# A change to a kernel

A Trainium2 kernel in raw Bass for eight cores. Each change is traced through the code before it is run; then its result is given, and at the end why.

## The inputs

From the reference program:

~~~python
D_MODEL = 1024
BATCH = 8
SEQ = 2048
DEPTH = 2
DEC_BATCH = 32
DEC_SEQ = 32
PAST_LEN = 1024
CHUNK = 64
LEFT_CHUNKS = 8
BAND = (LEFT_CHUNKS + 1) * CHUNK
Q_BLOCK = 128
HEAD_DIM = 64
A_HEADS = D_MODEL // (2 * HEAD_DIM)
B_HEADS = D_MODEL // HEAD_DIM
D_FF = 4 * D_MODEL
REL_CLIP = 128
ROPE_THETA = 10000.0
EPS = 1e-6
NEG_INF = -1e30
N_A = DEPTH // 2
N_B = DEPTH - N_A
def setup_inputs(seed: int = 0) -> dict:
    key = jax.random.key(seed)
    ks = jax.random.split(key, 20)
    f32 = jnp.float32
    lb = min(LEFT_CHUNKS * CHUNK, PAST_LEN)
    def nrm(k, shape, scale):
        return jax.random.normal(k, shape, f32) * scale
    return {
        "x_prompt": nrm(ks[0], (BATCH, SEQ, D_MODEL), 1.0),
        "x_sample": nrm(ks[1], (DEC_BATCH, DEC_SEQ, D_MODEL), 1.0),
        "cache_a_k": nrm(ks[2], (N_A, DEC_BATCH, PAST_LEN, A_HEADS, 2 * HEAD_DIM), 1.0),
        "cache_a_v": nrm(ks[3], (N_A, DEC_BATCH, PAST_LEN, A_HEADS, 2 * HEAD_DIM), 1.0),
        "cache_b_k": nrm(ks[4], (DEC_BATCH, lb, B_HEADS, HEAD_DIM), 1.0),
        "cache_b_v": nrm(ks[5], (DEC_BATCH, lb, B_HEADS, HEAD_DIM), 1.0),
        "g_attn": 1.0 + nrm(ks[6], (DEPTH, D_MODEL), 0.02),
        "w_a_qkv": nrm(ks[7], (N_A, D_MODEL, 3 * D_MODEL), D_MODEL ** -0.5),
        "a_lambda": nrm(ks[8], (N_A, 4, HEAD_DIM), 0.1),
        "a_subln": 1.0 + nrm(ks[9], (N_A, 2 * HEAD_DIM), 0.02),
        "w_a_o": nrm(ks[10], (N_A, D_MODEL, D_MODEL), D_MODEL ** -0.5),
        "g_kv": 1.0 + nrm(ks[11], (D_MODEL,), 0.02),
        "w_kv": nrm(ks[12], (D_MODEL, 2 * D_MODEL), D_MODEL ** -0.5),
        "w_b_q": nrm(ks[13], (N_B, D_MODEL, D_MODEL), D_MODEL ** -0.5),
        "b_rel": nrm(ks[14], (N_B, B_HEADS, 2 * REL_CLIP + 1), 0.5),
        "w_b_o": nrm(ks[15], (N_B, D_MODEL, D_MODEL), D_MODEL ** -0.5),
        "g_mlp": 1.0 + nrm(ks[16], (DEPTH, D_MODEL), 0.02),
        "w_ff1": nrm(ks[17], (DEPTH, D_MODEL, D_FF), D_MODEL ** -0.5),
        "w_ff2": nrm(ks[18], (DEPTH, D_FF, D_MODEL), 0.5 * D_FF ** -0.5),
        "g_final": 1.0 + nrm(ks[19], (D_MODEL,), 0.02),
    }
~~~

## The kernel

This version passes the check below. Parts that the changes do not touch are left out, as marked.

~~~python
import math
from collections import defaultdict
from contextlib import ExitStack
import numpy as np
import concourse.bass as bass
import concourse.mybir as mybir
from concourse.bass_utils import run_bass_kernel_spmd
F32 = mybir.dt.float32
BF16 = mybir.dt.bfloat16
AF = mybir.ActivationFunctionType
ALU = mybir.AluOpType
AX = mybir.AxisListType
D = 1024
SEQ = 2048
NT = 17
NTOK = NT * 128
PAST = 1024
DFF = 4096
EPS = 1e-6
# ... lines 20 to 23 left out
LAM0 = 0.8 - 0.6 * math.exp(-0.3 * 0)
# ... lines 25 to 29 left out
    def __init__(self, sem, step=1):
        self.sem = sem
        self.step = step
        self.total = 0
        self.base = 0
    def up(self):
        self.total += self.step
        return self.sem, self.step
    def at(self, k):
        return self.base + k * self.step
    def next_phase(self):
        self.base = self.total
def prompt_steps(layer):
    steps = []
    for j in range(4):
# ... lines 45 to 51 left out
        for n, kb in enumerate(kbs):
# ... lines 53 to 61 left out
def plan_a0():
# ... lines 63 to 69 left out
    ns, total = len(steps), 8 * 136
    count = 8 * ns
    last = {}
    for g in range(count):
        last[9 * (g // ns) + steps[g % ns]["j"]] = g
    need = {}
# ... lines 76 to 101 stand in the diff
                tau += 1
            elif mm < mark[g]:
                mm += 1
                if mm in ends:
                    pairs[g].append(ends.index(mm))
            else:
                break
    done, turns, turn_of = defaultdict(list), defaultdict(list), {}
    for f, g in last.items():
# ... lines 111 to 117 stand in the diff
(A0_STEPS, A0_NS, A0_G, A0_LAST, A0_MARK, A0_TURN_MARK, A0_TURN_STEP, A0_PAIRS, A0_TURN_AT, A0_DONE, A0_TURNS, A0_TURN_OF) = plan_a0()
A0_NTURN = len(A0_TURN_MARK)
def build_nc():
    nc = bass.Bass("TRN2", target_bir_lowering=False)
    def din(name, shape):
        return nc.dram_tensor(name, list(shape), F32, kind="ExternalInput").ap()
# ... lines 124 to 157 left out
    with ExitStack() as es:
        sigs = []
        def sig(name, step=1):
            s = Sig(es.enter_context(nc.semaphore(name)), step)
            sigs.append(s)
            return s
# ... lines 164 to 166 left out
        def sbuf(stack, name, shape, dt):
            uniq[0] += 1
            return stack.enter_context(nc.sbuf_tensor("%s_%d" % (name, uniq[0]), list(shape), dt))
        def psum(name, shape, dt):
            return es.enter_context(nc.psum_tensor(name, list(shape), dt))
# ... lines 172 to 183 left out
        neglam = sbuf(es, "neglam", [128, 1], F32)
        gsubr = sbuf(es, "gsubr", [128, 128], F32)
        PS_S = [psum("pss0", [128, 2, 512], F32), psum("pss1", [128, 2, 512], F32)]
        PS_O = psum("pso", [128, 4, 512], F32)
# ... lines 188 to 191 left out
        def obank(k):
            return PS_O[:, k, :]
        cs_in, pat_in, lamb_in, gsub_in = dsig("cs_in"), dsig("pat_in"), dsig("lamb_in"), dsig("gsub_in")
        x_in = [dsig("x_in%d" % t) for t in range(NT)]
        ss_clear, sq_done, var_done, root_done, rstd_done = sig("ss_clear"), sig("sq_done"), sig("var_done"), sig("root_done"), sig("rstd_done")
        grow_in, xn_done, xt_done, a_done = dsig("grow_in"), sig("xn_done"), sig("xt_done"), sig("a_done")
        w_in = [dsig("w_in%d" % i) for i in range(4)]
        lam_step, lam_exp = sig("lam_step"), sig("lam_exp")
        q_done, qprod_done, qlow_done, qhigh_done, qt_done, b_done = sig("q_done"), sig("qprod_done"), sig("qlow_done"), sig("qhigh_done"), sig("qt_done"), sig("b_done")
        wkv_in = [dsig("wkv_in0"), dsig("wkv_in1")]
        kv_done, kprod_done, krot_done = sig("kv_done"), sig("kprod_done"), sig("krot_done")
        kst_done, vst_done, k16_done, v_done = sig("kst_done"), sig("vst_done"), sig("k16_done"), sig("v_done")
        ktr_done, kt_done = sig("ktr_done"), sig("kt_done")
        turn_done, turned = sig("turn_done"), sig("turned")
        kout = [dsig("kout%d" % i) for i in range(4)]
        vout = [dsig("vout%d" % i) for i in range(4)]
        zero_done = sig("zero_done")
        qk_done, sb_done, exp_done, diag_done, pv_done = sig("qk_done"), sig("sb_done"), sig("exp_done"), sig("diag_done"), sig("pv_done")
        fin_dve, fin_act, fin_pool, on_done, o_done = sig("fin_dve"), sig("fin_act"), sig("fin_pool"), sig("on_done"), sig("o_done")
        mask_in, g_in, g_done = dsig("mask_in"), dsig("g_in"), sig("g_done")
        ck_in = [dsig("ck_in0"), dsig("ck_in1")]
        cv_in = [dsig("cv_in0"), dsig("cv_in1")]
        ckt_done, ckc_done, sqk_done, ssb_done, sexp_done, spv_done = (
            sig("ckt_done"), sig("ckc_done"), sig("sqk_done"), sig("ssb_done"), sig("sexp_done"), sig("spv_done"))
        proj_done, h_done = sig("proj_done"), sig("h_done")
        w1_in = [dsig("w1_in0"), dsig("w1_in1")]
        w2_in = [dsig("w2_in0"), dsig("w2_in1")]
        up_done, relu_done, h1_done, down_done = sig("up_done"), sig("relu_done"), sig("h1_done"), sig("down_done")
        ext_in, ext_done, rep_out = dsig("ext_in"), sig("ext_done"), dsig("rep_out")
        ys_done = sig("ys_done")
# ... lines 222 to 225 left out
        def act_squares(e, t, junk):
            e.activation(out=junk[:], in_=h[:, t, :], func=AF.Square, accum_out=ss[:, t:t + 1]).then_inc(*sq_done.up())
        def dve_clear_ss(e):
            e.memset(ss[:], 0.0).then_inc(*ss_clear.up())
        def dve_rstd(e):
            e.wait_ge(sq_done.sem, sq_done.at(NT))
            e.tensor_scalar(rstd[:], ss[:], 1.0 / D, EPS, ALU.mult, ALU.add).then_inc(*var_done.up())
            e.wait_ge(root_done.sem, root_done.at(1))
            e.reciprocal(rstd[:], rstd[:]).then_inc(*rstd_done.up())
# ... lines 235 to 237 left out
        def dve_norm_rows(e, xn, grow, k0):
            for t in range(NT):
# ... lines 240 to 242 left out
                e.scalar_tensor_tensor(xn[k % 2][:], h[:, t, :], rstd[:, t:t + 1], grow[:], ALU.mult, ALU.mult).then_inc(*xn_done.up())
# ... lines 244 to 253 left out
        def act_norm_rows(e, k0):
            for t in range(NT):
                k = k0 + t
                e.wait_ge(xt_done.sem, xt_done.at(k + 1))
                e.activation(out=A[:, :, t * 128:(t + 1) * 128], in_=sbank16(k % 2, 0).rearrange("p (k c) -> p k c", k=8),
                             func=AF.Copy).then_inc(*a_done.up())
# ... lines 260 to 263 left out
        def phase_q0(B, grow, xn, junk, Wq, tcq, tsq, qr, lamb, lamt):
            r4 = "p (g c f) -> p g c f"
            with nc.Block() as block:
                @block.sync
                def _(e):
# ... lines 269 to 273 left out
                    e.dma_start(out=gsubr[:], in_=asub_d.partition_broadcast(128)).then_inc(*gsub_in.up())
# ... lines 275 to 292 left out
                def _(e):
# ... lines 294 to 296 left out
                    e.tensor_tensor(lamt[:, 0:64], lamb[:, 0:64], lamb[:, 64:128], ALU.mult).then_inc(*lam_step.up())
                    e.tensor_tensor(lamt[:, 64:128], lamb[:, 128:192], lamb[:, 192:256], ALU.mult).then_inc(*lam_step.up())
                    e.wait_ge(lam_step.sem, lam_step.at(2))
                    e.reduce_sum(lams[:, 0:1], lamt[:, 0:64], AX.X).then_inc(*lam_step.up())
                    e.reduce_sum(lams[:, 1:2], lamt[:, 64:128], AX.X).then_inc(*lam_step.up())
                    e.wait_ge(lam_exp.sem, lam_exp.at(1))
                    e.tensor_tensor(neglam[:], lams[:, 3:4], lams[:, 2:3], ALU.subtract).then_inc(*lam_step.up())
# ... lines 304 to 310 stand in the diff
                    dve_norm_rows(e, xn, grow, 0)
                    e.wait_ge(cs_in.sem, cs_in.at(2))
                    for t in range(NT):
                        pb = t % 2
                        cosb = cs[:, t, 0:32].unsqueeze(1).unsqueeze(1).broadcast_to([128, 16, 2, 32])
                        sinb = cs[:, t, 32:64].unsqueeze(1).unsqueeze(1).broadcast_to([128, 16, 2, 32])
# ... lines 317 to 324 left out
                        e.tensor_tensor(tc, src4, cosb, ALU.mult).then_inc(*qprod_done.up())
                        e.tensor_tensor(ts, src4, sinb, ALU.mult).then_inc(*qprod_done.up())
# ... lines 327 to 329 left out
                        e.tensor_tensor(dst4[:, :, 1, :], tc[:, :, 1, :], ts[:, :, 0, :], ALU.add).then_inc(*qhigh_done.up())
                @block.scalar
                def _(e):
# ... lines 333 to 342 left out
                    for t in range(NT):
                        e.wait_ge(qt_done.sem, qt_done.at(t + 1))
                        e.activation(out=B[:, :, t * 128:(t + 1) * 128],
                                     in_=obank(t % 4).bitcast(BF16).rearrange("p (k c) -> p k c", k=8), func=AF.Copy).then_inc(*b_done.up())
# ... lines 347 to 377 left out
        def phase_q1(B, grow, xn, Wq):
            nq = 8 * len(BLOCKS)
            with nc.Block() as block:
# ... lines 381 to 395 left out
                def _(e):
                    act_norm_rows(e, 0)
                    for n_ in range(nq):
                        c, (c0, n) = n_ // len(BLOCKS), BLOCKS[n_ % len(BLOCKS)]
                        e.wait_ge(q_done.sem, q_done.at(n_ + 1))
                        e.activation(out=B[:, c, c0:c0 + n], in_=obank(n_ % 4)[:, 0:n], func=AF.Copy).then_inc(*b_done.up())
# ... lines 402 to 423 left out
        def pe_kv(e, u, Wkv, k16, KT_unused, free_psum):
# ... lines 425 to 435 left out
            def turn(idx):
                P, c0 = kv_place(idx)
                e.wait_ge(k16_done.sem, k16_done.at(u * NKV + idx + 1))
# ... lines 439 to 446 left out
        def dve_kt(e, u, idx, KT):
            P, c0 = kv_place(idx)
            e.wait_ge(ktr_done.sem, ktr_done.at(u * NKV + idx + 1))
            e.tensor_copy(KT[:, c0:c0 + P], kv_slot(idx)[1].bitcast(BF16)[:, 0:P]).then_inc(*kt_done.up())
        def act_vst(e, u, idx, vstage):
# ... lines 452 to 458 left out
            e.activation(out=vstage[idx % 4][0:P, :], in_=kv_slot(idx)[0][0:P, 128:256], func=AF.Copy).then_inc(*vst_done.up())
        def act_k16(e, u, idx, kstage, k16):
# ... lines 461 to 464 left out
            e.activation(out=k16[idx % 4][0:P, :], in_=kstage[idx % len(kstage)][0:P, :], func=AF.Copy).then_inc(*k16_done.up())
# ... lines 466 to 486 left out
            e.dma_start(out=out_k[r0:r0 + P, u * 128:(u + 1) * 128], in_=kstage[idx % nk][0:P, :]).then_inc(*kout[idx % nk].up())
            e.wait_ge(vst_done.sem, vst_done.at(k + 1))
            e.dma_start(out=out_v[r0:r0 + P, u * 128:(u + 1) * 128], in_=vstage[idx % 4][0:P, :]).then_inc(*vout[idx % 4].up())
        def pool_load_wkv(e, u, Wkv, srcs):
            if u >= 2:
# ... lines 492 to 498 stand in the diff
                return PS_O[:, 2 + q % 2, :]
            def f_turn(tau):
                return PS_O[:, 2 + tau % 2, :].bitcast(BF16)
            with nc.Block() as block:
                @block.sync
                def _(e):
                    for q in range(72):
                        v, k = q // 9, q % 9
                        c0, n = pair_cols(k)
                        e.wait_ge(krot_done.sem, krot_done.at(q + 1))
                        e.dma_start(out=ak_d[c0:c0 + n, v * 128:(v + 1) * 128].rearrange("(i p) d -> p i d", p=128),
                                    in_=KST[q % 2][:, 0:n].rearrange("p (i d) -> p i d", d=128)).then_inc(*kout[q % 2].up())
                        e.wait_ge(vst_done.sem, vst_done.at(q + 1))
                        e.dma_start(out=av_d[c0:c0 + n, v * 128:(v + 1) * 128].rearrange("(i p) d -> p i d", p=128),
                                    in_=VST[q % 2][:, 0:n].rearrange("p (i d) -> p i d", d=128)).then_inc(*vout[q % 2].up())
                    for i in range(2):
                        e.wait_ge(kout[i].sem, kout[i].total)
                        e.wait_ge(vout[i].sem, vout[i].total)
                @block.gpsimd
                def _(e):
                    def load_w(v):
                        if v >= 2:
                            e.wait_ge(kv_done.sem, kv_done.at(9 * (v - 1)))
                        for i in range(2):
                            src = wqkv_d[:, D + i * D + v * 128:D + i * D + (v + 1) * 128]
                            e.dma_start(out=W[v % 2][:, :, i * 128:(i + 1) * 128], in_=src.rearrange("(k p) n -> p k n", p=128)).then_inc(*wkv_in[v % 2].up())
                    def load_cache(u):
                        if u:
                            e.wait_ge(pv_done.sem, pv_done.at(A0_NS * u))
                        e.dma_start(out=CK[:], in_=cakt_d[u]).then_inc(*ck_in[0].up())
                        e.dma_start(out=CV[:], in_=cavx_d[u]).then_inc(*cv_in[0].up())
                    def rotate(q):
                        c0, n = pair_cols(q % 9)
# ... lines 532 to 541 stand in the diff
                        e.wait_ge(vst_done.sem, vst_done.at(q + 1))
# ... lines 543 to 559 stand in the diff
                        for f in A0_DONE[g - 1]:
                            if f % 9 == 8 and f // 9 + 1 < 8:
                                load_cache(f // 9 + 1)
                @block.vector
                def _(e):
                    def products(q):
                        c0, n = pair_cols(q % 9)
                        m, t0 = n // 128, 2 * (q % 9)
                        e.wait_ge(kv_done.sem, kv_done.at(q + 1))
                        if q >= 2:
                            e.wait_ge(krot_done.sem, krot_done.at(q - 1))
                        src = f_kv(q)[:, 0:n].rearrange("p (i g f) -> p i g f", i=m, f=32)
                        cosb = cs[:, t0:t0 + m, 0:32].unsqueeze(2).broadcast_to([128, m, 4, 32])
                        sinb = cs[:, t0:t0 + m, 32:64].unsqueeze(2).broadcast_to([128, m, 4, 32])
                        e.tensor_tensor(TC[q % 2][:, 0:n].rearrange("p (i g f) -> p i g f", i=m, f=32), src, cosb, ALU.mult).then_inc(*kprod_done.up())
                        e.tensor_tensor(TS[q % 2][:, 0:n].rearrange("p (i g f) -> p i g f", i=m, f=32), src, sinb, ALU.mult).then_inc(*kprod_done.up())
                        if q >= 2:
# ... lines 577 to 588 stand in the diff
                            c0, n = pair_cols(tau % 9)
                            ins = e.tensor_copy(KT[tau // 9 % 2][:, c0:c0 + n], f_turn(tau)[:, 0:n])
                        at = 256
                        for f in A0_TURNS[tau]:
                            c0, n = pair_cols(f % 9)
# ... lines 594 to 631 stand in the diff
                    e.memset(half[:], -0.5).then_inc(*zero_done.up())
# ... lines 633 to 651 stand in the diff
                        e.wait_ge(qk_done.sem, qk_done.at(g + 1))
# ... lines 653 to 658 stand in the diff
                    def project(q, i, kc):
                        v, k = q // 9, q % 9
                        if i == 0 and kc == 0:
                            if k == 0:
                                e.wait_ge(wkv_in[v % 2].sem, wkv_in[v % 2].at(2 * (v // 2) + 2))
                            if q >= 2:
# ... lines 665 to 667 left out
                        ins = e.matmul(out, A[:, kc, t * 128:(t + 1) * 128], W[v % 2][:, kc, :].rearrange("p (x d) -> p x d", x=2),
# ... lines 669 to 671 left out
                    def turn(tau):
                        if tau < 72:
                            e.wait_ge(k16_done.sem, k16_done.at(tau + 1))
                            e.wait_ge(vst_done.sem, vst_done.at(tau + 1))
                            c0, n = pair_cols(tau % 9)
                            for i in range(n // 128):
                                ins = e.transpose(f_turn(tau)[:, i * 128:(i + 1) * 128], K16[tau % 2][:, i * 128:(i + 1) * 128], ident[:])
                        else:
                            e.wait_ge(turned.sem, turned.at(tau - 1))
                        at = 256
                        for f in A0_TURNS[tau]:
                            e.wait_ge(on_done.sem, on_done.at(f + 1))
                            for i in range(2 if f % 9 < 8 else 1):
                                ins = e.transpose(f_turn(tau)[:, at:at + 128], ON[f % 4][:, i, :], ident[:])
                                at += 128
                        ins.then_inc(*turn_done.up())
                    def fill(g):
                        while True:
                            tau, m = now["turn"], now["mm"]
# ... lines 691 to 699 left out
                    def scores(g):
                        u, st = g // A0_NS, A0_STEPS[g % A0_NS]
                        s, kt = PS_S[g % 2], KT[u % 2]
                        if st["kind"] == "keys":
# ... lines 704 to 707 left out
                            for b in range(2):
# ... lines 709 to 711 left out
                                for a in range(2):
                                    ins = e.matmul(s[:, a, b * 256:b * 256 + n], kt[64 * a:64 * a + 64, kb * 128:(kb + 1) * 128],
                                                   B[64 * a:64 * a + 64, u, q0:q0 + n], start=True, stop=not st["diag"])
# ... lines 715 to 718 left out
                        elif st["kind"] == "new":
                            e.wait_ge(turned.sem, turned.at(9 * u + 9))
                            e.wait_ge(exp_done.sem, exp_done.at(g - 1))
                            for a in range(2):
                                e.matmul(s[:, a, 0:128], kt[64 * a:64 * a + 64, SEQ:SEQ + 128], B[64 * a:64 * a + 64, u, SEQ:SEQ + 128], start=True, stop=False)
                            for a in range(2):
                                ins = e.matmul(s[:, a, 0:128], mkl[64 * a:64 * a + 64, 1, :], mkr[64 * a:64 * a + 64, 1, :], start=False, stop=True)
                        else:
                            e.wait_ge(ck_in[0].sem, ck_in[0].at(u + 1))
                            e.wait_ge(exp_done.sem, exp_done.at(g - 1))
                            for x in range(2):
                                c0 = SEQ + 32 * (st["i"] + x)
                                for b in range(8):
                                    for a in range(2):
                                        ins = e.matmul(s[:, a, x * 256 + b * 32:x * 256 + b * 32 + 32],
                                                       CK[64 * a:64 * a + 64, st["i"] + x, b * 128:(b + 1) * 128],
                                                       B[64 * a:64 * a + 64, u, c0:c0 + 32], start=True, stop=True)
                        ins.then_inc(*qk_done.up())
                    def values(g):
                        u, st = g // A0_NS, A0_STEPS[g % A0_NS]
# ... lines 739 to 745 stand in the diff
                            for i in range(2):
                                for b in range(2):
                                    if st["diag"] and b > i:
                                        continue
                                    c = b * 256 + (i * 128 if not (st["diag"] and b) else 0)
                                    for a in range(2):
                                        ins = e.matmul(PS_O[:, i, a * 129:a * 129 + 129], pt[:, a, c:c + 128], vx[:, 2 * st["i"] + b, :],
                                                       start=(st["first"] and b == 0 and a == 0), stop=(st["diag"] and b == i), skip_group_check=True)
                        elif st["kind"] == "new":
                            e.wait_ge(v_done.sem, v_done.at(9 * u + 9))
                            for a in range(2):
                                ins = e.matmul(PS_O[:, 0, a * 129:a * 129 + 129], pt[:, a, 0:128], vx[:, 16, :], start=(a == 0), stop=False, skip_group_check=True)
                        else:
                            e.wait_ge(cv_in[0].sem, cv_in[0].at(u + 1))
                            for b in range(8):
                                for a in range(2):
                                    for x in range(2):
                                        s32 = 32 * (st["i"] + x)
                                        ins = e.matmul(PS_O[s32:s32 + 32, 0, a * 129:a * 129 + 129], pt[:, a, x * 256 + b * 32:x * 256 + b * 32 + 32],
                                                       CV[:, st["i"] + x, b, :], start=False, stop=(b == 7), skip_group_check=True)
                        ins.then_inc(*pv_done.up())
                    e.wait_ge(zero_done.sem, zero_done.at(3))
                    for g in range(-5, 0):
                        fill(g)
                    scores(0)
                    scores(1)
                    for g in range(A0_G):
                        if g + 2 < A0_G:
# ... lines 774 to 780 stand in the diff
            layer_now[0] = 1
            steps = prompt_steps(1)
            NS = len(steps)
            sbufs = [PS_S[0][:], PS_S[1][:], PS_O[:, 2:4, :]]
            with nc.Block() as block:
                @block.sync
                def _(e):
# ... lines 788 to 797 left out
                    for i in range(4):
                        if kout[i].total > kout[i].base:
                            e.wait_ge(kout[i].sem, kout[i].total)
                        e.wait_ge(vout[i].sem, vout[i].total)
                @block.gpsimd
                def _(e):
                    def wkv(u):
                        pool_load_wkv(e, u, Wkv, [wkv_d[:, u * 128:(u + 1) * 128], wkv_d[:, D + u * 128:D + (u + 1) * 128]])
                    def load(u, s):
# ... lines 807 to 809 left out
                        e.dma_start(out=CK[s % 2][:], in_=cbk_d[s, :, u * 128:(u + 1) * 128].rearrange("(b p) d -> p b d", p=128)).then_inc(*ck_in[s % 2].up())
                        for a in range(2):
                            vv = cbv_d[s, :, u * 128 + 64 * a:u * 128 + 64 * a + 64].rearrange("(b p) d -> p b d", p=128)
                            e.dma_start(out=CV[s % 2][:, :, a, 64 * a:64 * a + 64], in_=vv).then_inc(*cv_in[s % 2].up())
                    e.memset(V[:], 0.0).then_inc(*zero_done.up())
                    e.memset(Vs[:], 0.0).then_inc(*zero_done.up())
                    for i in range(2):
                        e.memset(CV[i][:], 0.0).then_inc(*zero_done.up())
# ... lines 818 to 820 left out
                    for u in range(8):
                        e.wait_ge(g_in.sem, g_in.at(2 * u + 2))
                        e.tensor_tensor(G[:], G[:], Mk[:].unsqueeze(1).broadcast_to([128, 2, GW]), ALU.add).then_inc(*g_done.up())
# ... lines 824 to 836 left out
                def _(e):
                    def bias(u, n):
# ... lines 839 to 848 left out
                        e.scalar_tensor_tensor(SB[n % 2][:, :, c0:c1], sbufs[n % 3][:, :, c0:c1], 0.125,
                                               G[:, :, u0 + c0:u0 + c1], ALU.mult, ALU.add).then_inc(*sb_done.up())
                    def finish(u, j):
# ... lines 852 to 854 left out
                        if f:
                            e.wait_ge(o_done.sem, o_done.at(f))
                        e.tensor_copy(T5[:, 0:n], obank(0)[:, 0:n]).then_inc(*fin_dve.up())
                        e.wait_ge(fin_act.sem, fin_act.at(2 * f + 2))
                        e.wait_ge(fin_dve.sem, fin_dve.at(f + 1))
                        e.tensor_tensor(B[:, u, col0:col0 + n], T5[:, 0:n], T1[0][:, 0:n], ALU.mult).then_inc(*o_done.up())
                    def sample_bias(u, s):
# ... lines 862 to 867 left out
                        for a in range(2):
                            bS, sb_ = sbank(s % 2, 1 - a), SB[s % 2]
                            gs = G[:, a, 128:640].rearrange("p (s x) -> p s x", x=128)[:, :, 0:32]
                            e.scalar_tensor_tensor(sb_[:, a, 0:128].rearrange("p (s x) -> p s x", x=32),
                                                   bS[:, 0:128].rearrange("p (s x) -> p s x", x=32), 0.125, gs,
                                                   ALU.mult, ALU.add).then_inc(*ssb_done.up())
                            e.scalar_tensor_tensor(sb_[0:32, a, 256:288], bS[0:32, 256:288], 0.125, G[0:32, a, 0:32],
                                                   ALU.mult, ALU.add).then_inc(*ssb_done.up())
                    for u in range(8):
# ... lines 877 to 880 left out
                        for n, st in enumerate(steps):
                            if n + 2 < NS:
                                bias(u, n + 2)
                            if st["final"]:
                                e.wait_ge(pv_done.sem, pv_done.at(u * NS + n + 1))
# ... lines 886 to 891 left out
                def _(e):
                    def weights(u, n):
# ... lines 894 to 897 left out
                        if k >= 3:
                            e.wait_ge(pv_done.sem, pv_done.at(k - 2))
                        e.activation(out=PT[n % 3][:, :, c0:c1], in_=SB[n % 2][:, :, c0:c1], func=AF.Exp).then_inc(*exp_done.up())
                    def inverse(u, j):
# ... lines 902 to 904 left out
                        if f:
                            e.wait_ge(o_done.sem, o_done.at(f))
                        e.activation(out=t1, in_=obank(1)[:, 0:n], func=AF.Ln).then_inc(*fin_act.up())
                        e.wait_ge(fin_act.sem, fin_act.at(2 * f + 1))
                        e.activation(out=t1, in_=t1, func=AF.Exp, scale=-1.0).then_inc(*fin_act.up())
                    def keys(u, s):
# ... lines 911 to 914 left out
                        e.activation(out=CKT[s % 2][:], in_=sbank16(s % 2, 0)[:, 0:512], func=AF.Copy).then_inc(*ckc_done.up())
# ... lines 916 to 923 left out
                    for u in range(8):
                        for idx in range(NKV):
# ... lines 926 to 928 left out
                            if k >= 2:
                                e.wait_ge(k16_done.sem, k16_done.at(k - 1))
# ... lines 931 to 933 left out
                            e.activation(out=kstage[idx % 2][0:P, :], in_=kv_slot(idx)[0][0:P, 0:128], func=AF.Copy).then_inc(*kst_done.up())
# ... lines 935 to 939 left out
                        for n, st in enumerate(steps):
                            if n + 2 < NS:
                                weights(u, n + 2)
                            if st["final"]:
                                e.wait_ge(pv_done.sem, pv_done.at(u * NS + n + 1))
# ... lines 945 to 956 left out
                def _(e):
# ... lines 958 to 968 left out
                    def values(u, n):
# ... lines 970 to 975 left out
                        if first and j:
                            f = u * 5 + j - 1
                            e.wait_ge(fin_dve.sem, fin_dve.at(f + 1))
                            e.wait_ge(fin_act.sem, fin_act.at(2 * f + 1))
# ... lines 980 to 982 left out
                        e.matmul(obank(1)[:, c0:c1], epat[:, 1, :], pt[:, 1, c0:c1], start=False, stop=final).then_inc(*pv_done.up())
# ... lines 984 to 1007 left out
                    def sample_values(u, s):
# ... lines 1009 to 1012 left out
                        if s == 0:
                            f = u * 5 + 3
                            e.wait_ge(fin_dve.sem, fin_dve.at(f + 1))
                            e.wait_ge(fin_act.sem, fin_act.at(2 * f + 1))
# ... lines 1017 to 1027 left out
                    for u in range(8):
                        def free_psum(e):
                            if u:
                                e.wait_ge(fin_dve.sem, fin_dve.at(u * 5))
                                e.wait_ge(fin_act.sem, fin_act.at(2 * u * 5 - 1))
# ... lines 1033 to 1052 left out
        def phase_out(B, Wo, junk, src, wsig):
            with nc.Block() as block:
# ... lines 1055 to 1069 left out
                def _(e):
                    dve_clear_ss(e)
                    for t in range(NT):
                        e.wait_ge(proj_done.sem, proj_done.at(t + 1))
                        e.tensor_tensor(h[:, t, :], PS_S[t % 2][:].rearrange("p a n -> p (a n)"), h[:, t, :], ALU.add).then_inc(*h_done.up())
# ... lines 1075 to 1085 left out
        def phase_mlp(l, grow, xn, junk, W1, W2, H1, RL, ext):
# ... lines 1087 to 1089 left out
            with nc.Block() as block:
# ... lines 1091 to 1100 left out
                def _(e):
# ... lines 1102 to 1108 left out
                    def squares(i):
                        c0, n = BLOCKS[work[i][1]]
                        if i >= 2:
                            e.wait_ge(down_done.sem, down_done.at(downs[i - 1]))
                        for fc in range(8):
                            e.wait_ge(relu_done.sem, relu_done.at(i * 8 + fc + 1))
                            e.tensor_tensor(H1[i % 2][:, fc, 0:n], RL[fc % 2][:, 0:n], RL[fc % 2][:, 0:n], ALU.mult).then_inc(*h1_done.up())
# ... lines 1116 to 1150 left out
                def _(e):
# ... lines 1152 to 1157 left out
                    for i, (fg, bi) in enumerate(work):
                        for tt in range(tiles[i]):
# ... lines 1160 to 1163 left out
                            e.tensor_tensor(h[:, t, :], PS_S[t % 2][:].rearrange("p a n -> p (a n)"), h[:, t, :], ALU.add).then_inc(*h_done.up())
# ... lines 1165 to 1167 left out
                    def up(i):
                        fg, bi = work[i]
                        c0, n = BLOCKS[bi]
                        if bi == 0:
                            e.wait_ge(w1_in[fg % 2].sem, w1_in[fg % 2].at(4 * (fg // 2) + 4))
                        if fg == 0:
                            e.wait_ge(a_done.sem, a_done.at((c0 + n) // 128))
                        for fc in range(8):
                            k = i * 8 + fc
                            if k >= 4:
                                e.wait_ge(relu_done.sem, relu_done.at(k - 3))
                            for kc in range(8):
                                ins = e.matmul(obank(fc % 4)[:, 0:n], W1[fg % 2][:, kc, fc * 128:(fc + 1) * 128], A[:, kc, c0:c0 + n],
                                               start=(kc == 0), stop=(kc == 7))
                            ins.then_inc(*up_done.up())
# ... lines 1183 to 1207 left out
        def phase_y(grow, ys):
            with nc.Block() as block:
                @block.sync
                def _(e):
# ... lines 1212 to 1215 left out
                    for i in range(3):
                        e.wait_ge(y_out[i].sem, y_out[i].total)
                @block.vector
                def _(e):
                    e.wait_ge(grow_in.sem, grow_in.at(1))
                    for t in range(NT):
                        if t >= 3:
                            e.wait_ge(y_out[t % 3].sem, y_out[t % 3].at(t // 3))
                        e.scalar_tensor_tensor(ys[t % 3][:], h[:, t, :], rstd[:, t:t + 1], grow[:], ALU.mult, ALU.mult).then_inc(*ys_done.up())
        for layer in range(2):
            with ExitStack() as es_l:
                B = sbuf(es_l, "B%d" % layer, [128, 8, NTOK], BF16)
                with ExitStack() as es_q:
# ... lines 1229 to 1232 left out
                    if layer == 0:
# ... lines 1234 to 1238 left out
                        phase_q0(B, grow, xn, junk, Wq, tcq, tsq, qr, lamb, lamt)
                    else:
                        phase_q1(B, grow, xn, Wq)
                with ExitStack() as es_a:
                    def ring(name, n, shape, dt):
                        return [sbuf(es_a, "%s%d" % (name, i), shape, dt) for i in range(n)]
                    if layer == 0:
                        KT = ring("KT", 2, [128, NTOK], BF16)
                        Vx = ring("Vx", 2, [128, NT, 129], BF16)
                        PT = ring("PT", 3, [128, 2, 512], BF16)
# ... lines 1249 to 1258 stand in the diff
                        VST = ring("VST", 2, [128, 256], F32)
# ... lines 1260 to 1266 stand in the diff
                        Vs = sbuf(es_a, "Vs", [32, 4, 2, 128], BF16)
                        PT = ring("PT", 3, [128, 2, 512], BF16)
                        T1 = ring("T1", 1, [128, 512], F32)
                        CK = ring("CK", 2, [128, 4, 128], BF16)
                        CV = ring("CV", 2, [128, 4, 2, 128], BF16)
                        CKT = ring("CKT", 2, [128, 512], BF16)
                        PTs = ring("PTs", 2, [128, 2, 256], BF16)
                        PTn = ring("PTn", 2, [32, 2, 32], BF16)
                        Wkv = ring("Wkv", 2, [128, 8, 256], BF16)
                        kstage = ring("kst", 2, [128, 128], F32)
                        vstage = ring("vst", 4, [128, 128], F32)
                        k16 = ring("k16_", 4, [128, 128], BF16)
                        T5 = sbuf(es_a, "T5", [128, 512], F32)
                        SB = ring("SB", 2, [128, 2, 512], F32)
                        G = sbuf(es_a, "G", [128, 2, GW], F32)
                        Mk = sbuf(es_a, "Mk", [128, GW], F32)
                        phase_a1(B, KT, V, Vs, PT, T1, T5, SB, G, Mk, CK, CV, CKT, PTs, PTn, Wkv, kstage, vstage, k16)
                with ExitStack() as es_o:
                    Wo = sbuf(es_o, "Wo", [128, 8, D], BF16)
                    junk = sbuf(es_o, "junko", [128, D], BF16)
                    phase_out(B, Wo, junk, wao_d if layer == 0 else wbo_d, w_in[2 + layer])
# ... lines 1288 to 1302 left out
def _const_tables():
    half = 32
# ... lines 1305 to 1372 left out
~~~

## The check

Each version is built for the chip and then run in the instruction-level simulator with its race detector on. The run must end, and the outputs must be finite and agree with the reference within bounds. A version can fail by a data race, a semaphore race, a deadlock, NaN or inf, wrong values, a read of memory that it has not written, or a refusal by the build. The simulator fills memory that was never written with NaN and refuses most reads of bytes that still belong to an earlier tile.

## Change 1, to the kernel above

~~~diff
--- before.py
+++ after.py
@@ -76,26 +76,26 @@
     for u in range(8):
         for k in range(9):
             g = u * ns + (k * (k + 1) // 2 + k if k < 8 else 36) - 3
-            need[g] = max(need.get(g, 0), min(total, 136 * u + 16 * (k + 1) - (8 if k == 8 else 0) + 12))
+            need[g] = max(need.get(g, 0), min(total, 136 * u + 16 * (k + 1) - (8 if k == 8 else 0) + 10))
     weight = [2.5 if steps[g % ns]["first"] else 1.0 for g in range(count)]
     whole = sum(weight[:count - 20])
-    mark = {-5: 16, -4: 27, -3: 32, -2: 43}
+    mark = {-5: 16, -4: 25, -3: 32, -2: 41}
     m, w = 50, 0.0
     for g in range(-1, count):
         w += weight[g] if g >= 0 else 0.0
         m = max(m, need.get(g, 0), min(total, round(50 + (total - 50) * w / whole)))
         mark[g] = m
-    for g in range(count, count + 3):
+    for g in range(count, count + 5):
         mark[g] = total
     for g in range(count - 2, -1, -1):
         mark[g] = max(mark[g], mark[g + 1] - 7)
     ends = [136 * (q // 9) + min(16 * (q % 9 + 1), 136) for q in range(72)]
     full = min(g for g in mark if mark[g] >= total)
-    turn_mark = [min(total, x + (8 if q % 9 == 7 else 12)) for q, x in enumerate(ends)] + [total] * 3
-    turn_step = [-5] * 71 + [full + 2, count - 14, count - 7, count + 2]
+    turn_mark = [min(total, x + (8 if q % 9 == 7 else 10)) for q, x in enumerate(ends)] + [total] * 3
+    turn_step = [-5] * 71 + [full + 2, count - 14, count - 7, count + 4]
     pairs, turn_at = defaultdict(list), defaultdict(list)
     mm = tau = 0
-    for g in range(-5, count + 3):
+    for g in range(-5, count + 5):
         while True:
             if tau < len(turn_mark) and turn_mark[tau] <= mm and turn_step[tau] <= g:
                 turn_at[g].append(tau)
@@ -111,7 +111,7 @@
         done[g].append(f)
     step_of = {t: g for g in turn_at for t in turn_at[g]}
     for f in sorted(last):
-        tau = min([t for t in step_of if step_of[t] >= last[f] + 3 and len(turns[t]) < 3] + [len(turn_mark) - 1])
+        tau = min([t for t in step_of if step_of[t] >= last[f] + 4 and len(turns[t]) < 3] + [len(turn_mark) - 1])
         turn_of[f] = tau
         turns[tau].append(f)
     return steps, ns, count, last, mark, turn_mark, turn_step, pairs, turn_at, done, turns, turn_of
@@ -304,7 +304,7 @@
                     e.wait_ge(lam_step.sem, lam_step.at(5))
                     e.tensor_scalar(neglam[:], neglam[:], -LAM0, 1.0, ALU.add, ALU.mult)
                     e.wait_ge(gsub_in.sem, gsub_in.at(1))
-                    e.tensor_scalar(gsubr[:], gsubr[:], 1.0 - LAM0, 0.0, ALU.mult, ALU.add)
+                    e.tensor_scalar(gsubr[:], gsubr[:], (1.0 - LAM0) * math.sqrt(128.0), 0.0, ALU.mult, ALU.add)
                     dve_rstd(e)
                     e.wait_ge(rstd_done.sem, rstd_done.at(1))
                     e.wait_ge(grow_in.sem, grow_in.at(1))
@@ -492,7 +492,7 @@
                 e.wait_ge(kv_done.sem, kv_done.at((u - 1) * NKV))
             for i, src in enumerate(srcs):
                 e.dma_start(out=Wkv[u % 2][:, :, i * 128:(i + 1) * 128], in_=src.rearrange("(k p) n -> p k n", p=128)).then_inc(*wkv_in[u % 2].up())
-        def phase_a0(B, KT, Vx, PT, W, CK, CV, OC, TM, ON, OF, TC, TS, KST, VST, K16, S4, half):
+        def phase_a0(B, KT, Vx, PT, W, CK, CV, OC, SQ, ON, TC, TS, KST, VST, K16, S4, half):
             def pair_cols(k):
                 return (k * 256, 256) if k < 8 else (SEQ, 128)
             def f_kv(q):
@@ -532,10 +532,13 @@
                         tc, ts, dst = [x[q % 2][:, 0:n].rearrange("p (g c f) -> p g c f", c=2, f=32) for x in (TC, TS, KST)]
                         e.wait_ge(kprod_done.sem, kprod_done.at(2 * q + 2))
                         if q >= 2:
-                            e.wait_ge(k16_done.sem, k16_done.at(q - 1))
                             e.wait_ge(kout[q % 2].sem, kout[q % 2].at(q // 2))
                         e.tensor_tensor(dst[:, :, 0, :], tc[:, :, 0, :], ts[:, :, 1, :], ALU.subtract)
                         e.tensor_tensor(dst[:, :, 1, :], tc[:, :, 1, :], ts[:, :, 0, :], ALU.add).then_inc(*krot_done.up())
+                        e.wait_ge(krot_done.sem, krot_done.at(q + 1))
+                        if q >= 2:
+                            e.wait_ge(turn_done.sem, turn_done.at(q - 1))
+                        e.tensor_copy(K16[q % 2][:, 0:n], KST[q % 2][:, 0:n]).then_inc(*k16_done.up())
                     def values16(q):
                         v, k = q // 9, q % 9
                         c0, n = pair_cols(k)
@@ -543,17 +546,26 @@
                         if v >= 2:
                             e.wait_ge(pv_done.sem, pv_done.at(A0_NS * (v - 1)))
                         e.tensor_copy(Vx[v % 2][:, 2 * k:2 * k + n // 128, 0:128], VST[q % 2][:, 0:n].rearrange("p (i d) -> p i d", d=128)).then_inc(*v_done.up())
+                    def squares(f):
+                        n = 2 if f % 9 < 8 else 1
+                        e.wait_ge(fin_dve.sem, fin_dve.at(5 * f + 4))
+                        if f:
+                            e.wait_ge(fin_dve.sem, fin_dve.at(5 * f))
+                        e.tensor_tensor(SQ[:, 0:n, :], OC[f % 2][:, 0:n, 0:129], OC[f % 2][:, 0:n, 0:129], ALU.mult).then_inc(*fin_pool.up())
                     def power(f):
-                        e.wait_ge(fin_dve.sem, fin_dve.at(6 * f + 6))
+                        e.wait_ge(fin_dve.sem, fin_dve.at(5 * f + 5))
                         e.tensor_tensor(S4[f % 2][:, 6:8], S4[f % 2][:, 4:6], half[:], ALU.pow).then_inc(*fin_pool.up())
                     load_w(0)
                     load_w(1)
                     load_cache(0)
-                    for g in range(-5, A0_G + 3):
+                    for g in range(-5, A0_G + 5):
+                        for q in A0_PAIRS[g]:
+                            rotate(q)
                         for f in A0_DONE[g - 1]:
+                            squares(f)
+                        for f in A0_DONE[g - 2]:
                             power(f)
                         for q in A0_PAIRS[g]:
-                            rotate(q)
                             values16(q)
                             if q % 9 == 8 and q // 9 + 2 < 8:
                                 load_w(q // 9 + 2)
@@ -577,12 +589,6 @@
                             e.wait_ge(v_done.sem, v_done.at(q - 1))
                             e.wait_ge(vout[q % 2].sem, vout[q % 2].at(q // 2))
                         e.tensor_copy(VST[q % 2][:, 0:n], f_kv(q)[:, 256:256 + n]).then_inc(*vst_done.up())
-                    def keys16(q):
-                        c0, n = pair_cols(q % 9)
-                        e.wait_ge(krot_done.sem, krot_done.at(q + 1))
-                        if q >= 2:
-                            e.wait_ge(turn_done.sem, turn_done.at(q - 1))
-                        e.tensor_copy(K16[q % 2][:, 0:n], KST[q % 2][:, 0:n]).then_inc(*k16_done.up())
                     def turned_out(tau):
                         e.wait_ge(turn_done.sem, turn_done.at(tau + 1))
                         if tau < 72:
@@ -594,38 +600,31 @@
                             ins = e.tensor_copy(B[:, f // 9, c0:c0 + n], f_turn(tau)[:, at:at + n])
                             at += n
                         ins.then_inc(*turned.up())
-                    def end_block(f):
+                    def differ(f):
                         n = 2 if f % 9 < 8 else 1
-                        oc, tm, of, s4 = OC, TM, OF[f % 2], S4[f % 2]
-                        e.wait_ge(pv_done.sem, pv_done.at(A0_LAST[f] + 1))
-                        if f:
-                            e.wait_ge(fin_dve.sem, fin_dve.at(6 * f))
-                        e.tensor_copy(oc[:, 0:n, :], PS_O[:, 0:n, 0:258]).then_inc(*fin_dve.up())
-                        e.wait_ge(fin_dve.sem, fin_dve.at(6 * f + 1))
+                        oc, s4 = OC[f % 2], S4[f % 2]
+                        e.wait_ge(fin_act.sem, fin_act.at(f + 1))
                         if f >= 2:
                             e.wait_ge(on_done.sem, on_done.at(f - 1))
-                        e.reciprocal(s4[:, 0:2 * n].rearrange("p (i a) -> p i a", a=2), oc[:, 0:n, 128:258:129]).then_inc(*fin_dve.up())
-                        e.wait_ge(fin_dve.sem, fin_dve.at(6 * f + 2))
+                        e.reciprocal(s4[:, 0:n], oc[:, 0:n, 257]).then_inc(*fin_dve.up())
+                        e.wait_ge(fin_dve.sem, fin_dve.at(5 * f + 1))
+                        e.scalar_tensor_tensor(s4[:, 2:2 + n], oc[:, 0:n, 128], neglam[:, 0:1], s4[:, 0:n], ALU.mult, ALU.mult).then_inc(*fin_dve.up())
+                        e.wait_ge(fin_dve.sem, fin_dve.at(5 * f + 2))
+                        e.tensor_scalar(oc[:, 0:n, 128], oc[:, 0:n, 128], math.sqrt(128 * EPS), 1.0, ALU.mult, ALU.mult).then_inc(*fin_dve.up())
                         for i in range(n):
-                            ins = e.tensor_scalar(tm[:, i, :], oc[:, i, 129:257], s4[:, 2 * i + 1:2 * i + 2], neglam[:, 0:1], ALU.mult, ALU.mult)
+                            ins = e.scalar_tensor_tensor(oc[:, i, 0:128], oc[:, i, 129:257], s4[:, 2 + i:3 + i], oc[:, i, 0:128], ALU.mult, ALU.add)
                         ins.then_inc(*fin_dve.up())
-                        e.wait_ge(fin_dve.sem, fin_dve.at(6 * f + 3))
-                        for i in range(n):
-                            ins = e.scalar_tensor_tensor(of[:, i, :], oc[:, i, 0:128], s4[:, 2 * i:2 * i + 1], tm[:, i, :], ALU.mult, ALU.add)
-                        ins.then_inc(*fin_dve.up())
-                        e.wait_ge(fin_dve.sem, fin_dve.at(6 * f + 4))
-                        for i in range(n):
-                            ins = e.scalar_tensor_tensor(tm[:, i, :], of[:, i, :], 1.0 / 128, of[:, i, :], ALU.mult, ALU.mult, accum_out=s4[:, 4 + i:5 + i])
-                        ins.then_inc(*fin_dve.up())
-                        e.wait_ge(fin_dve.sem, fin_dve.at(6 * f + 5))
-                        e.tensor_scalar(s4[:, 4:6], s4[:, 4:6], EPS, 1.0, ALU.add, ALU.mult).then_inc(*fin_dve.up())
+                    def add_squares(f):
+                        n = 2 if f % 9 < 8 else 1
+                        e.wait_ge(fin_pool.sem, fin_pool.at(2 * f + 1))
+                        e.reduce_sum(S4[f % 2][:, 4:4 + n], SQ[:, 0:n, :], AX.X).then_inc(*fin_dve.up())
                     def scale_block(f):
                         n = 2 if f % 9 < 8 else 1
-                        e.wait_ge(fin_pool.sem, fin_pool.at(f + 1))
+                        e.wait_ge(fin_pool.sem, fin_pool.at(2 * f + 2))
                         if f >= 4:
                             e.wait_ge(turn_done.sem, turn_done.at(A0_TURN_OF[f - 4] + 1))
                         for i in range(n):
-                            ins = e.scalar_tensor_tensor(ON[f % 4][:, i, :], OF[f % 2][:, i, :], S4[f % 2][:, 6 + i:7 + i], gsubr[:], ALU.mult, ALU.mult)
+                            ins = e.scalar_tensor_tensor(ON[f % 4][:, i, :], OC[f % 2][:, i, 0:128], S4[f % 2][:, 6 + i:7 + i], gsubr[:], ALU.mult, ALU.mult)
                         ins.then_inc(*on_done.up())
                     for i in range(2):
                         e.memset(S4[i][:], 1.0)
@@ -633,19 +632,25 @@
                     for i in range(2):
                         e.memset(Vx[i][:, :, 128:129], 1.0).then_inc(*zero_done.up())
                     e.wait_ge(zero_done.sem, zero_done.at(3))
-                    for g in range(-5, A0_G + 3):
-                        for f in A0_DONE[g - 1]:
-                            end_block(f)
-                        for q in A0_PAIRS[g - 1]:
-                            keys16(q)
+                    for g in range(-5, A0_G + 5):
                         for tau in A0_TURN_AT[g]:
                             turned_out(tau)
                         for q in A0_PAIRS[g]:
                             products(q)
+                        for f in A0_DONE[g - 1]:
+                            differ(f)
                         for f in A0_DONE[g - 2]:
+                            add_squares(f)
+                        for f in A0_DONE[g - 3]:
                             scale_block(f)
                 @block.scalar
                 def _(e):
+                    def take_block(f):
+                        n = 2 if f % 9 < 8 else 1
+                        e.wait_ge(pv_done.sem, pv_done.at(A0_LAST[f] + 1))
+                        if f >= 2:
+                            e.wait_ge(on_done.sem, on_done.at(f - 1))
+                        e.activation(out=OC[f % 2][:, 0:n, :], in_=PS_O[:, 0:n, 0:258], func=AF.Copy).then_inc(*fin_act.up())
                     for g in range(A0_G):
                         st = A0_STEPS[g % A0_NS]
                         n = st["cols"]
@@ -653,6 +658,9 @@
                         if g >= 3:
                             e.wait_ge(pv_done.sem, pv_done.at(g - 2))
                         e.activation(out=PT[g % 3][:, :, 0:n], in_=PS_S[g % 2][:, :, 0:n], func=AF.Exp, scale=0.125).then_inc(*exp_done.up())
+                        for f in A0_DONE[g - 1]:
+                            take_block(f)
+                    take_block(71)
                 @block.tensor
                 def _(e):
                     now = dict(mm=0, turn=0)
@@ -739,7 +747,7 @@
                         f, pt, vx = 9 * u + st["j"], PT[g % 3], Vx[u % 2]
                         e.wait_ge(exp_done.sem, exp_done.at(g + 1))
                         if st["first"] and f:
-                            e.wait_ge(fin_dve.sem, fin_dve.at(6 * (f - 1) + 1))
+                            e.wait_ge(fin_act.sem, fin_act.at(f))
                         if st["kind"] == "keys":
                             if st["i"] == st["j"]:
                                 e.wait_ge(v_done.sem, v_done.at(9 * u + st["i"] + 1))
@@ -774,7 +782,7 @@
                             scores(g + 2)
                         fill(g)
                         values(g)
-                    for g in range(A0_G, A0_G + 3):
+                    for g in range(A0_G, A0_G + 5):
                         fill(g)
             next_phase()
         def phase_a1(B, KT, V, Vs, PT, T1, T5, SB, G, Mk, CK, CV, CKT, PTs, PTn, Wkv, kstage, vstage, k16):
@@ -1249,10 +1257,9 @@
                         W = ring("W", 2, [128, 8, 256], BF16)
                         CK = sbuf(es_a, "CK", [128, 4, PAST], BF16)
                         CV = sbuf(es_a, "CV", [128, 4, 8, 129], BF16)
-                        OC = sbuf(es_a, "OC", [128, 2, 258], F32)
-                        TM = sbuf(es_a, "TM", [128, 2, 128], F32)
+                        OC = ring("OC", 2, [128, 2, 258], F32)
+                        SQ = sbuf(es_a, "SQ", [128, 2, 129], F32)
                         ON = ring("ON", 4, [128, 2, 128], BF16)
-                        OF = ring("OF", 2, [128, 2, 128], F32)
                         TC = ring("TC", 2, [128, 256], F32)
                         TS = ring("TS", 2, [128, 256], F32)
                         KST = ring("KST", 2, [128, 256], F32)
@@ -1260,7 +1267,7 @@
                         K16 = ring("K16", 2, [128, 256], BF16)
                         S4 = ring("S4", 2, [128, 8], F32)
                         half = sbuf(es_a, "half", [128, 2], F32)
-                        phase_a0(B, KT, Vx, PT, W, CK, CV, OC, TM, ON, OF, TC, TS, KST, VST, K16, S4, half)
+                        phase_a0(B, KT, Vx, PT, W, CK, CV, OC, SQ, ON, TC, TS, KST, VST, K16, S4, half)
                     else:
                         KT = sbuf(es_a, "KT", [128, NTOK], BF16)
                         V = sbuf(es_a, "V", [128, 16, 2, 128], BF16)
~~~

### Trace

1. Hunks in order.
- plan_a0: lookahead 12 becomes 10; marks -4 and -2 become 25 and 41; the tail grows from 3 to 5 steps; final `turn_step` is `count + 4`; blocks turn at `last[f] + 4`.
- phase_q0: `gsubr` gains a factor sqrt(128).
- phase_a0 signature: TM and OF go, SQ arrives, OC becomes a ring of two.
- gpsimd: `rotate` also writes K16 and increments `k16_done`; new `squares`; `power` waits on 5 per block; loop reordered.
- vector: `keys16` and `end_block` go; `differ` and `add_squares` arrive; `scale_block` reads OC; loop reordered.
- scalar: `take_block` copies PS_O banks 0 and 1 to OC and increments `fin_act`.
- tensor: first `values` of a block waits `fin_act`; tail runs 5 steps.
- allocations: OC ring of two, SQ added, TM and OF removed.

2. Space: per partition, OC adds 2064 B and SQ adds 1032 B; TM removes 1024 B and OF removes 2048 B. Net growth is 24 B, too small to sum further.

3. Arithmetic of the new normalisation. Let s1 and s2 be the denominators in columns 128 and 257. `differ` makes r = 1/s2, then s1·neglam·r, and adds it times the second half to the first half, giving s1·d. Column 128 becomes s1·sqrt(128·EPS). The sum over 129 columns is s1²(sum d² + 128·EPS). Its power -0.5 times sqrt(128), now in `gsubr`, gives d / sqrt(mean d² + EPS). The values are right.

4. Does moving K16 to the Pool engine lose an order? `rotate` waits `krot_done.at(q + 1)` before reading KST, and `turn_done.at(q - 1)` before overwriting K16. For q=2 that is turn 0, which read K16[0]. The removed wait `k16_done.at(q - 1)` guarded KST against the reader two pairs back; that reader is now an earlier Pool instruction on the same partitions. The Trainium skill's GPSIMD page says each core serves its own 16 partitions of every instruction and moves on after finishing its share, so Pool's own wait `krot_done.at(q)` in `rotate(q - 1)`, whose increment is on a Pool instruction issued after that read, shows the earlier read finished before the later write. The DMA's read of KST keeps its `kout` wait.

5. PSUM drain: `take_block(f)` waits `pv_done.at(A0_LAST[f] + 1)`, and the next block's first matmul waits `fin_act.at(f)`, which is f completed copies. For f=1 that is one copy, that of block 0. ACT may read PSUM. OC[f%2] is reused only after `on_done.at(f - 1)`, the scaling of block f-2. Both orders hold.

6. Step numbers of the blocks. The `need` expression places key pair k at `k * (k + 1) // 2 + k`, and 36 for k=8. So block j has j+1 key steps: block 0 is step 0 alone, block 1 is steps 1 and 2, block 7 ends at 35. Block 8 starts at 36 with "new", followed by cache steps that take `st["i"] + x` for x in 0, 1 over four cache slots, so i = 0 and 2; ns is 39. The construction lines 63 to 69 are left out, but whatever ns is, `load_cache(f // 9 + 1)` after f % 9 == 8 waits `A0_NS * u`, which fits block 8 closing each head. Hence last[8] = 38, last[9] = 39 and last[10] = 41. Blocks 8 and 9 finish on adjacent steps.

7. Increments of `fin_dve` for one block: reciprocal 1, the s4 product 2, the column scaling 3, the last row of the combine 4, `add_squares` 5. The waits name 5f+1, 5f+2, 5f+4 and 5f+5. They need all five increments of block f-1 to precede the first one of block f. Does the vector loop give that?

8. First trips. Vector step 1: `differ(0)`, count 0 to 4, waiting 1 and 2, each met. Step 2: DONE[1] is empty; DONE[0] gives `add_squares(0)`, count 5. It waits `fin_pool.at(1)`, from `squares(0)`, which needs fin_dve 4. Step 3: `differ(1)`, count 5 to 9, waits 6 and 7 met. Step 4: `add_squares(1)`, count 10. `power(0)` waits 5 and follows `squares(0)` on Pool. This is sound.

9. Middle trip at a head's end. Blocks 0 to 7 leave the count at 40: block 7 has `differ` at step 36 and `add_squares` at 37. Step 39: DONE[38] = [8], `differ(8)`, waits 41 and 42, count 44. Step 40: the loop text is

`for f in A0_DONE[g - 1]: differ(f)` then `for f in A0_DONE[g - 2]: add_squares(f)`.

DONE[39] = [9] comes first, DONE[38] = [8] second. `differ(9)` issues `reciprocal`, count 45, then `e.wait_ge(fin_dve.sem, fin_dve.at(5 * f + 1))`, which is 46. The missing increment is that of `add_squares(8)`, placed after this wait in the same Vector stream.

10. Can another source supply it? `fin_dve` is incremented in this phase only by `differ` and `add_squares`, both on Vector; `squares` and `power` increment `fin_pool`, `take_block` increments `fin_act`. `done[g].append(f)` uses the unshifted last step, so the adjacency is not spread out. `at` adds the phase base to targets and count alike. Vector therefore stops for good at step 40.

11. Does anything intervene earlier? `differ(9)` first waits `fin_act.at(10)` and `on_done.at(8)`; the latter is scaling of block 7 at Vector step 38. If any of those never came, Vector would only stop sooner. Pool reaches the same crossing: `squares(9)` waits 49 before `power(8)`, so Pool stalls too. PE later lacks `turned`, and the run ends there.

12. Remaining places. The tail: block 71 ends at count-1, scales at count+2, and turns at count+3 or later, inside the 5 extra steps. SQ is reused after `fin_dve.at(5 * f)`, which under ordered counting is `add_squares(f - 1)`. S4 columns 4 to 5 start at 1.0 from the memset, so `power` on a one-row block reads written bytes.

13. Weighing: no unordered access was found in the first 39 steps, and the values are right. The certain failure on every schedule is the Vector wait for 46 with the count at 45, at block 9 after block 8, before head 1's first result. The forecast is a deadlock in phase_a0.

Verdict before the run: it deadlocks (chance of passing: 4 in 100).

### Result

The version deadlocked.

~~~text
DeadlockException: Deadlock detected!
simulate(): machine quiescent with 5 timeline(s) still parked — deadlock:
  Core 0: DVE waits for an instruction of its own.
  Core 0: DVE is stuck at I-2746 (EventSemaphore, just before kernel.py:611): fin_dve (Sem169) is 45 and must be >= 46. DVE I-2747 (TensorScalarPtr, kernel.py:611) would add 1, but comes 1 instruction after this wait, on the same engine; 354 more instructions would add to it.
  Core 0: ACT is stuck at I-4436 (EventSemaphore, just before kernel.py:653): on_done (Sem172) is 8 and must be >= 9. DVE I-2758 (TensorScalarPtr, kernel.py:627) would add 1, but comes 12 instructions after I-2746, where DVE is stuck; 63 more instructions would add to it.
  Core 0: SP is stuck at I-1152 (EventSemaphore, just before kernel.py:509): krot_done (Sem146) is 13 and must be >= 14. PL I-1576 (TensorTensor, kernel.py:537) would add 1, but comes 17 instructions after I-1559, where PL is stuck; 58 more instructions would add to it.
  Core 0: PE is stuck at I-6490 (EventSemaphore, just before kernel.py:693): on_done (Sem172) is 8 and must be >= 9. DVE I-2758 (TensorScalarPtr, kernel.py:627) would add 1, but comes 12 instructions after I-2746, where DVE is stuck; 63 more instructions would add to it.
  Core 0: PL is stuck at I-1559 (EventSemaphore, just before kernel.py:554): fin_dve (Sem169) is 45 and must be >= 49. DVE I-2747 (TensorScalarPtr, kernel.py:611) would add 1, but comes 1 instruction after I-2746, where DVE is stuck; 354 more instructions would add to it.
~~~

## Trying a fix

Steps 9 to 11 of the trace found this: blocks 8 and 9 end on steps 38 and 39. DVE stands in `differ(9)` at `fin_dve` 45 of 46 ahead of `add_squares(8)`, and PL stands in `squares(9)` at 45 of 49 ahead of `power(8)`. Both loops must finish the older block first.

~~~diff
--- before.py
+++ after.py
@@ -562,8 +562,8 @@
                         for q in A0_PAIRS[g]:
                             rotate(q)
+                        for f in A0_DONE[g - 2]:
+                            power(f)
                         for f in A0_DONE[g - 1]:
                             squares(f)
-                        for f in A0_DONE[g - 2]:
-                            power(f)
                         for q in A0_PAIRS[g]:
                             values16(q)
@@ -638,8 +638,8 @@
                         for q in A0_PAIRS[g]:
                             products(q)
+                        for f in A0_DONE[g - 2]:
+                            add_squares(f)
                         for f in A0_DONE[g - 1]:
                             differ(f)
-                        for f in A0_DONE[g - 2]:
-                            add_squares(f)
                         for f in A0_DONE[g - 3]:
                             scale_block(f)
~~~

At step 40 `add_squares(8)` brings `fin_dve` to 45, then `differ(9)` brings it to 49; on Pool `power(8)` makes `fin_pool` 18 before `squares(9)` makes it 19. All waits then match their counts at every head's end. No space or total changes. `scale_block` stays one step later and turns one more. The remaining risk is a fault beyond block 9 that the deadlock hid, in the tail or in left-out lines; it looks small. Chance of passing: 88 in 100.

The patched version passed the check.

The run confirms the new order of both loops together; neither swap was run alone, and the patched version was not run on a chip. The sentence "Both loops must finish the older block first" is too strong: by the code the Vector swap alone lets `fin_dve` reach 45 and then 49, which frees Pool's `squares(9)` and then `power(8)`. The Pool swap keeps the order that the counts of `fin_pool` assume. The patch cures the fault and keeps the change. It gives up one overlap: where two blocks end on adjacent steps, `differ(f)` now stands behind `add_squares(f - 1)`, which waits for Pool's `squares(f - 1)`. The printed code shows no other place to mend.

## Why change 1 failed

The rule comes from the code and the message: a wait on one's own queue cannot be met by instructions behind it. A count of five per block holds only while all five of block f-1 come before the first of block f. In the earlier kernel `end_block` issued all six increments together, which protected these lines.

A chip would hang as well: the Trainium skill's page on debugging hangs names unsatisfiable semaphore waits as a cause.

The trace in hindsight. The forecast was right, and step 9 decided it.

Step 11 is false in "PE later lacks `turned`": PE parks on `on_done`, just before a transpose in `turn`. Its Pool wait of 49 is right.

Step 6 took the block lengths from the `need` expression and guessed the cache steps, since lines 63 to 69 are left out. The counts in the message settle that blocks 8 and 9 finish on adjacent steps.

Step 8 tried `fin_pool` for the first blocks only, so the crossing of `squares(9)` with `power(8)` on that semaphore went unseen: its count could have reached 18 without `power(8)`. By the code `add_squares(9)`, which waits for 19, would have stood ahead of `scale_block(8)` with the Vector loop alone mended (not run). The patched version orders both loops, so its counts keep their meaning.

To carry over. When one block's work is split over later loop steps but its stages still share a counting semaphore, run the count through the shortest block, where the next block's first stage is issued before the last block's final stage. A wait whose missing increment stands behind it on its own engine never ends.
